# A change to a kernel

A Trainium2 kernel in raw Bass. Each change is traced through the code before it is run; then its result is given, and at the end why.

## The inputs

From the reference program:

~~~python
D_MODEL = 1024
BATCH = 1
SEQ = 1024
DEPTH = 2
GRID_W = 64
Q_BLOCK = 128
HEAD_DIM = 64
EPS = 1e-6
ROPE_THETA = 10000.0
A_HEADS = 8
A_KV_HEADS = 2
A_GROUPS = A_HEADS // A_KV_HEADS
A_Q = A_HEADS * HEAD_DIM
A_KV = A_KV_HEADS * HEAD_DIM
A_OUT = A_Q
B_HEADS = 8
B_NOPE = 64
B_ROPE = 32
B_V = 64
B_Q_LORA = 256
B_KV_LORA = 128
B_OUT = B_HEADS * B_V
C_HEADS = 16
C_KV_HEADS = 4
C_GROUPS = C_HEADS // C_KV_HEADS
C_Q = C_HEADS * HEAD_DIM
C_KV = C_KV_HEADS * HEAD_DIM
WINDOW = 128
EVEN_IN = A_Q + 2 * A_KV + A_OUT + B_Q_LORA + B_KV_LORA + B_ROPE + B_OUT
EVEN_MIX = A_OUT + B_OUT
ODD_IN = C_Q + 2 * C_KV + C_Q
ODD_MIX = C_Q
N_EVEN = (DEPTH + 1) // 2
N_ODD = DEPTH // 2
DEPTH_2 = 1
CHUNK = 64
D_MIX = D_MODEL
D_LRU = D_MIX // 2
LRU_BLOCKS = 8
LRU_BLOCK = D_LRU // LRU_BLOCKS
CONV_WIDTH = 4
LRU_C = 8.0
GLA_HEADS = 4
GLA_DV = (D_MIX - D_LRU) // GLA_HEADS
GLA_DK = GLA_DV // 2
GLA_K = GLA_HEADS * GLA_DK
GLA_V = GLA_HEADS * GLA_DV
GATE_RANK = 16
GATE_TAU = 16.0
def setup_inputs(seed=0):
    out = dict(first_inputs(seed))
    for name, value in second_inputs(seed + 1).items():
        if name != "x":
            out[name + "_2"] = value
    return out
def setup_inputs(seed=0):
    import zlib
    import numpy as np
    out = dict(_drawn_inputs(seed))
    spreads = {}
    factors = {'norm_w': 8.0,
     'a_q_norm': 8.0,
     'a_k_norm': 8.0,
     'b_q_lora_norm': 8.0,
     'b_kv_lora_norm': 8.0,
     'c_sink': 8.0,
     'norm1_2': 2.899,
     'lru_ba_2': 36.326,
     'lru_bi_2': 32.542,
     'gla_b_alpha_2': 8.0,
     'gla_norm_2': 6.818,
     'norm2_2': 4.29,
     'final_norm_2': 7.767,
     'conv_b_2': 3.217}
    for name, (base, spread) in spreads.items():
        noise = np.random.default_rng([zlib.crc32(name.encode()), seed]).standard_normal(out[name].shape)
        drawn = base * np.exp(spread * noise) if base else spread * noise
        out[name] = __import__('jax').numpy.asarray(drawn.astype(out[name].dtype))
    for name, factor in factors.items():
        out[name] = (out[name] * factor).astype(out[name].dtype)
    return out
~~~

## The kernel

This version passes the check below. Parts that the changes do not touch are left out, as marked.

~~~python
from contextlib import ExitStack
import numpy as np
import concourse.bass as bass
from concourse import mybir
F32 = mybir.dt.float32
F32R = mybir.dt.float32r
ALU = mybir.AluOpType
ACT = mybir.ActivationFunctionType
AX_X = mybir.AxisListType.X
P = 128
SEQ = 1024
DM = 1024
TT = SEQ // P
DT = DM // P
HALF = 512
HD = 64
# ... lines 17 to 19 left out
A_HEADS, A_KV = 8, 2
B_HEADS, B_NOPE, B_ROPE = 8, 64, 32
# ... lines 22 to 55 left out
    at = angles(tok, B_ROPE)
# ... lines 57 to 65 left out
    at, where = 0, {}
# ... lines 67 to 73 left out
    def up(self, *key, by=1):
        self.n += by
        self.values[key] = self.n
        return self.sem, by
    def landed(self, *key):
        return self.up(*key, by=16)
    def at(self, *key):
        return self.sem, (1 if self.known is None else self.known[key])
# ... lines 82 to 88 left out
    def up(self, *key):
        return self.chain.up(self.name, *key)
    def at(self, *key):
        return self.chain.at(self.name, *key)
def rows(i, n=P):
    return slice(i * n, (i + 1) * n)
def halves(h):
    return slice(h * HALF, (h + 1) * HALF)
def build(nc, d, where, known):
    pe, act, dve, pool, sp = nc.tensor, nc.scalar, nc.vector, nc.gpsimd, nc.sync
    ctx = ExitStack()
    signals = {}
    def signal(name):
        signals[name] = Signal(ctx.enter_context(nc.semaphore(name)), known[name] if known else None)
        return signals[name]
    BASE = 16512
    def place(name, kb, shape, dt=F32):
        return nc.alloc_sbuf_tensor_at(name, shape, dt, offset=BASE + int(kb * 1024))
# ... lines 107 to 109 left out
    ps = ctx.enter_context(nc.psum_tensor("ps", [P, 8, HALF], F32))
# ... lines 111 to 115 left out
    GS = place("GS", 1.0, [P, 2, DT])
    ONEC = place("ONEC", 1.0625, [P, 1])
    CS = place("CS", 1.09375, [P, DT])
    MS, SR, RC, RC2 = (place(n, 1.125 + 0.03125 * i, [P, TT]) for i, n in enumerate(("MS", "SR", "RC", "RC2")))
# ... lines 120 to 123 left out
    NM, RS, RI, MX, ES = (place(n, 1.53125 + 0.03125 * i, [P, 4]) for i, n in enumerate(("NM", "RS", "RI", "MX", "ES")))
# ... lines 125 to 141 left out
    class Stage:
        def __init__(self, x, squares, high, low):
            self.x, self.sq, self.high, self.low = x, squares, high, low
# ... lines 145 to 147 left out
    class Tile:
        def __init__(self, pieces, kt=DT, m=P, gone="act", after=None):
            self.pieces, self.kt, self.m, self.gone, self.after = pieces, kt, m, gone, after
    tiles = []
    def tile(*args, **more):
        tiles.append(Tile(*args, **more))
        return len(tiles) - 1
    def cols(w, c0, m=P):
        v = w.rearrange("(k p) n -> p k n", p=P)
        return lambda dst: [(dst, v[:, :, c0:c0 + m])]
    w_loaded = [signal("w_loaded0"), signal("w_loaded1")]
    w_high, w_low, w_used = signal("w_high"), signal("w_low"), signal("w_used")
    ev_act, ev_dve = signal("ev_act"), signal("ev_dve")
    def evicted(t):
        return (ev_act if tiles[t].gone == "act" else ev_dve).at(t)
    def sp_weights(t):
        s, w = t % 2, tiles[t]
        if t >= 2:
            sp.wait_ge(*w_low.at(t - 2))
        for value in w.after() if w.after else ():
            sp.wait_ge(*value)
        for dst, src in w.pieces(WR[:, s, 0:w.kt, 0:w.m]):
            sp.dma_start(dst, src).then_inc(*w_loaded[s].landed(t))
    def act_high(t):
        s, w = t % 2, tiles[t]
        act.wait_ge(*w_loaded[s].at(t))
        if t >= 2:
            act.wait_ge(*w_used.at(t - 2))
        act.activation(WH[:, s, 0:w.kt, 0:w.m], WR[:, s, 0:w.kt, 0:w.m], ACT.Copy).then_inc(*w_high.up(t))
    def pool_low(t):
        s, w = t % 2, tiles[t]
        pool.wait_ge(*w_high.at(t))
        pool.tensor_tensor(WL[:, s, 0:w.kt, 0:w.m], WR[:, s, 0:w.kt, 0:w.m], WH[:, s, 0:w.kt, 0:w.m].bitcast(F32),
                           ALU.subtract).then_inc(*w_low.up(t))
    def pe_tile(t, high, low, made=None, beside=None):
        s, w = t % 2, tiles[t]
        pe.wait_ge(*w_low.at(t))
        if t >= 2:
            pe.wait_ge(*evicted(t - 2))
        for k in range(w.kt):
            if made:
                pe.wait_ge(*made(k))
            for n, (wt, x) in enumerate(((WH, high), (WH, low), (WL, high))):
                for h in range(2):
                    last = pe.matmul(ps[0:w.m, 2 * s + h, :], wt[:, s, k, 0:w.m], x[:, k, halves(h)],
                                     start=(k == 0 and n == 0), stop=(k == w.kt - 1 and n == 2))
            if k == w.kt - 1:
                last.then_inc(*w_used.up(t))
            if beside:
                beside(k)
    def act_evict(t, dst, func=ACT.Copy, scale=1.0):
        act.wait_ge(*w_used.at(t))
        act.activation(dst, pair(2 * (t % 2), slice(0, tiles[t].m)), func, scale=scale).then_inc(*ev_act.up(t))
    even_in, odd_in, second_in = d["even_w_in"][0], d["odd_w_in"][0], d["w_in_2"][0]
    EVEN_GATES = [tile(cols(even_in, c0 + i * P)) for i in range(4) for c0 in (E_GA, E_GB)]
    EVEN_QK = [tile(cols(even_in, E_Q + i * P)) for i in range(5)]
    EVEN_V = tile(cols(even_in, E_V))
    EVEN_KR = tile(cols(even_in, E_KR, B_ROPE), m=B_ROPE)
    EVEN_LAT = [tile(cols(even_in, E_CQ + i * P)) for i in range(3)]
    uq = d["b_w_uq"][0].rearrange("(k p) (h e) -> p k h e", p=P, e=B_NOPE + B_ROPE)
    def nope(i):
        def pieces(dst):
            v = dst.rearrange("p k (h e) -> p k h e", h=2)
            return [(v[:, k, :, :], uq[:, k, 2 * i:2 * i + 2, 0:B_NOPE]) for k in range(2)]
        return pieces
    def ropes(i):
        def pieces(dst):
# ... lines 215 to 223 stand in the diff
    ODD_KV = [tile(cols(odd_in, O_K + i * P)) for i in range(4)]
    ODD_OUT = [tile(cols(d["odd_w_out"][0], i * P), gone="dve") for i in range(8)]
    S_LRU = [tile(cols(second_in, S_LX + i * P)) for i in range(4)]
    S_Z16 = tile(cols(second_in, S_Z + 16 - P))
    S_KEY = [tile(cols(second_in, S_K + i * P)) for i in range(2)]
    S_VAL = [tile(cols(second_in, S_V + i * P)) for i in range(4)]
    S_QRY = [tile(cols(second_in, S_Q + i * P)) for i in range(2)]
    S_GATES = [tile(cols(second_in, c0 + i * P)) for c0 in (S_LG, S_G) for i in range(4)]
    S_OUT = [tile(cols(d["w_out_2"][0], i * P), gone="dve") for i in range(8)]
    FFN = [tile(cols(d["w_ffn_in_2"][0], g * D_FF + i * 2 * P + v * P), gone=("act", "dve")[g])
           for i in range(D_FF // (2 * P)) for v in range(2) for g in range(2)]
    def act_tiles(ts, evict, first=False, upto=None):
        if first:
            act_high(ts[0])
        for i, t in enumerate(ts):
            if upto is None or t + 1 <= upto:
                act_high(t + 1)
# ... lines 241 to 244 left out
    def act_square(n, f, buffer=None, gain=1.0, made=sq_made, summed=sq_summed, at=FIRST):
# ... lines 246 to 248 left out
        act.activation(buffer[:, f % 2, :], at.x[:, f, :], ACT.Square, scale=gain).then_inc(*made.up(n, f))
# ... lines 250 to 267 left out
    def dve_spread(n, rc, at=FIRST):
# ... lines 269 to 271 left out
    def pe_spread(n, at=FIRST):
# ... lines 273 to 277 left out
    def dve_normalize(n, gain, shift, turned=None, at=FIRST):
        dve.wait_ge(*spread_turned.at(turned or n))
        for f in range(DT + 1):
# ... lines 281 to 285 left out
            if f:
                p = f - 1
                dve.wait_ge(*n_high.at(n, p))
                dve.scalar_tensor_tensor(at.low[:, p, :], T1[:, p % 2, :], shift[:, p:p + 1] if shift is not None else 0.0,
                                         at.high[:, p, :].bitcast(F32), ALU.add, ALU.subtract).then_inc(*n_low.up(n, p))
    def act_normalize(n, shift, at=FIRST):
        for f in range(DT):
            act.wait_ge(*n_scaled.at(n, f))
            act.activation(at.high[:, f, :], T1[:, f % 2, :], ACT.Identity,
                           bias=shift[:, f:f + 1] if shift is not None else 0.0).then_inc(*n_high.up(n, f))
    m_high, m_low = signal("m_high"), signal("m_low")
    def act_split_mix(n):
        for f in range(DT):
            act.activation(HH[:, f, :], MIX[:, f, :], ACT.Copy).then_inc(*m_high.up(n, f))
    def dve_split_mix(n):
        for f in range(DT):
            dve.wait_ge(*m_high.at(n, f))
            dve.tensor_tensor(HL[:, f, :], MIX[:, f, :], HH[:, f, :].bitcast(F32), ALU.subtract).then_inc(*m_low.up(n, f))
# ... lines 304 to 307 left out
    def act_out_tiles(ts, n, more=None, at=FIRST):
        for f, t in enumerate(ts):
            if f + 1 < DT:
                act_high(t + 1)
# ... lines 312 to 359 left out
        before = two_before(layer, t)
# ... lines 361 to 367 left out
        before = two_before(layer, t)
# ... lines 369 to 391 left out
    def act_mod_columns(layer, t):
        act.wait_ge(*mod_sum.at(layer, t))
        act.activation(MOD[:, 24 * layer + 4 * t:24 * layer + 4 * t + 4], ps[:, 6 + t % 2, 0:4],
                       ACT.Copy).then_inc(*mod_moved.up(layer, t))
# ... lines 396 to 440 left out
    def act_start():
# ... lines 442 to 450 left out
        for f in range(DT):
            act.wait_ge(*x_turned.at(f))
            act.activation(X[:, f, :], pair(2 * (f % 2)), ACT.Copy).then_inc(*x_copied.up(f))
# ... lines 454 to 487 left out
    def dve_modulate():
        for f in range(DT + 1):
# ... lines 490 to 495 left out
            if f:
                p = f - 1
                dve.wait_ge(*n_high.at(0, p))
                dve.tensor_tensor(HL[:, p, :], T1[:, p % 2, :], HH[:, p, :].bitcast(F32), ALU.subtract).then_inc(
                    *n_low.up(0, p))
    def act_modulate():
        act.wait_ge(*mod_made.at(0, "gain"))
        for f in range(DT):
            if f % 2 == 0:
                if f >= 2:
                    act.wait_ge(*n_low.at(0, f - 2))
                act.activation(T1[:, 0, :], XN[:, f, :], ACT.Identity, bias=MOD[:, f:f + 1],
                               scale=GS[:, 0, f:f + 1]).then_inc(*act_scaled.up(f))
# ... lines 509 to 511 left out
            act.activation(HH[:, f, :], T1[:, f % 2, :], ACT.Copy).then_inc(*n_high.up(0, f))
# ... lines 513 to 556 left out
    SWAPA, BLK, SWAPB = place("SWAPA", 43, [P, P]), place("BLK", 43.5, [P, P]), place("SWAPB", 79, [P, P])
    COSB, SINB = place("COSB", 111.5, [P, SEQ]), place("SINB", 115.5, [P, SEQ])
    LAT, SQ2, WDL = place("LAT", 3, [P, 3, SEQ]), place("SQ2", 15, [P, 3, SEQ]), place("WDL", 27, [P, 2, SEQ])
    CQH, CQL = place("CQH", 183.5, [P, 2, SEQ], F32R), place("CQL", 191.5, [P, 2, SEQ], F32R)
    CKH, CKL = place("CKH", 199.5, [P, 1, SEQ], F32R), place("CKL", 203.5, [P, 1, SEQ], F32R)
    tables_in = signal("tables_in")
    rope_mm, rope_turned = signal("rope_pe").steps("mm", "turned")
    rope_copied, rope_sr = signal("rope_act").steps("copied", "sr")
    rope_ms, rope_rc, rope_spread, rope_parts, rope_added, rope_done = signal("rope_dve").steps(
        "ms", "rc", "spread", "parts", "added", "done")
    va_turned, va_copied, krs_high, krs_low = signal("va_turned"), signal("va_copied"), signal("krs_high"), signal("krs_low")
# ... lines 568 to 580 left out
    def act_rope_copy(t, r, gain, rows_=slice(0, P), square=True, G=None):
        g = (G if G is not None else RG0)[rows_, r % 2, :]
        act.wait_ge(*w_used.at(t))
        if not square:
            act.activation(g, pair(2 * (t % 2), rows_), ACT.Copy, scale=gain).then_inc(*ev_act.up(t))
            return
        act.activation(g, pair(2 * (t % 2), rows_), ACT.Copy, scale=gain).then_inc(*rope_copied.up(r))
        act.activation(RSQ[rows_, r % 2, :], pair(2 * (t % 2), rows_), ACT.Square).then_inc(*ev_act.up(t))
    def pe_rope_swap(t, r, swap, rows_=slice(0, P), G=None):
        g = (G if G is not None else RG0)[rows_, r % 2, :]
        pe.wait_ge(*ev_act.at(t))
        for h in range(2):
            last = pe.matmul(ps[rows_, 6 + h, :], swap[rows_, rows_], g[:, halves(h)], start=True, stop=True)
        return last
# ... lines 595 to 609 left out
    def dve_rope_add(r, dst, cos, sin, rows_=slice(0, P), G=None, T2=None):
# ... lines 611 to 614 left out
        dve.tensor_tensor(dst, t2, g, ALU.add).then_inc(*rope_added.up(r))
    def pe_even_proj():
        pe.wait_ge(*tables_in.at(6))
        for j, t in enumerate(EVEN_PROJ):
# ... lines 619 to 625 left out
            if 1 <= j < 6:
# ... lines 627 to 631 left out
                pe_rope_norm(EVEN_QK[r], r).then_inc(*rope_mm.up(r))
            if j == 6:
                pe.wait_ge(*rope_parts.at(4, 0))
                pe_rope_swap(EVEN_KR, 5, SWAPB, slice(0, B_ROPE)).then_inc(*rope_mm.up(5))
                pe.wait_ge(*rope_done.at(4))
                pe.wait_ge(*ev_act.at(EVEN_V))
# ... lines 638 to 643 left out
        for n in range(2):
            pe.wait_ge(*lat_spread.at(n))
            pe.wait_ge(*ev_act.at(EVEN_LAT[2]))
# ... lines 647 to 649 left out
    def pe_latent_sums(c):
        pe.wait_ge(*ev_act.at(EVEN_LAT[c]))
        if c == 0:
            pe.wait_ge(*va_copied.at())
# ... lines 654 to 657 left out
    def act_even_proj():
        act.wait_ge(*qk_gains.at())
        for j, t in enumerate(EVEN_PROJ):
# ... lines 661 to 664 left out
            if j < 5:
# ... lines 666 to 668 left out
                if j >= 2:
                    act.wait_ge(*rope_added.at(j - 2))
# ... lines 671 to 673 left out
            elif j == 6:
                act.wait_ge(*rope_added.at(3))
                act_rope_copy(t, 5, 1.0, slice(0, B_ROPE), square=False)
                act.wait_ge(*rope_added.at(5))
                act.activation(KRS[0:32, :], RWD[0:32, :], ACT.Copy).then_inc(*krs_high.up(0))
                act.activation(KRS[32:64, :], RWD[0:32, :], ACT.Copy).then_inc(*krs_high.up(1))
            else:
                c = j - 7
                act.wait_ge(*w_used.at(t))
                act.activation(LAT[:, c, :], pair(2 * (t % 2)), ACT.Copy).then_inc(*lat_copied.up(c))
                act.activation(SQ2[:, c, :], pair(2 * (t % 2)), ACT.Square).then_inc(*ev_act.up(t))
# ... lines 685 to 687 left out
        for j, hi in enumerate((CQH[:, 0, :], CQH[:, 1, :], CKH[:, 0, :])):
            act.wait_ge(*lat_scaled.at(j))
            act.activation(hi, LAT[:, j, :], ACT.Copy).then_inc(*lat_high.up(j))
# ... lines 691 to 693 left out
    def dve_even_proj():
        dve.wait_ge(*tables_in.at(6))
        for j in range(1, 7):
            if j >= 2:
                r = j - 2
                dve.wait_ge(*rope_turned.at(r))
                dve.wait_ge(*rope_added.at(r))
                dve.tensor_tensor(QKA[:, r, :], QKA[:, r, :], pair(4), ALU.mult).then_inc(*rope_done.up(r))
            if j < 6:
                r = j - 1
                dve.wait_ge(*rope_mm.at(r))
                dve_rope_norm(r)
                if r:
                    dve.wait_ge(*rope_added.at(r - 1))
                dve_rope_add(r, QKA[:, r, :], COSA, SINA)
        dve.wait_ge(*rope_mm.at(5))
        dve.wait_ge(*rope_added.at(4))
        dve_rope_add(5, RWD[0:B_ROPE, :], COSB, SINB, slice(0, B_ROPE))
        dve.wait_ge(*va_turned.at())
        dve.tensor_copy(VA[:, :, :].rearrange("p t n -> p (t n)"), pair(4)).then_inc(*va_copied.up())
        for i in range(2):
            dve.wait_ge(*krs_high.at(i))
            dve.tensor_tensor(KRS[64 + 32 * i:96 + 32 * i, :], RWD[0:32, :], KRS[0:32, :].bitcast(F32),
                              ALU.subtract).then_inc(*krs_low.up(i))
# ... lines 718 to 720 left out
        dve.tensor_tensor(S1[:, :], ps[:, 4, 0:TT], S1[:, :], ALU.add).then_inc(*lat_ms.up("both"))
# ... lines 722 to 731 left out
        for j, (hi, lo, gain) in enumerate(((CQH[:, 0, :], CQL[:, 0, :], col["q_lora"][:, 0:1]),
# ... lines 733 to 739 left out
            dve.tensor_tensor(lo, LAT[:, j, :], hi.bitcast(F32), ALU.subtract).then_inc(*lat_low.up(j))
    s_done, m_done, e_done, ri_done, p_scaled = (signal("s_done"), signal("m_done"), signal("e_done"), signal("ri_done"),
                                                 signal("p_scaled"))
    gated = signal("gated")
    t_done, h_out, l_out, pv_done, ot_done, o2_done = (signal("t_done"), signal("h_out"), signal("l_out"),
                                                       signal("pv_done"), signal("ot_done"), signal("o2_done"))
    q_high, k_high, r_high = signal("q_high"), signal("k_high"), signal("r_high")
    pool_made = signal("pool_made")
    mixed, ri_wide, v_high, v_low, bias_low, *pool_lows = pool_made.steps("mixed", "ri_wide", "v_high", "v_low", "bias_low",
                                                                          "q_low", "k_low", "r_low")
# ... lines 750 to 752 left out
    def pool_in_turn():
        pool.wait_ge(*pool_made.all_so_far())
    N = A_HEADS * TT
    class Dense:
        pass
    A = Dense()
    A.QD1, A.QD2 = place("A_QD1", 3, [P, 2, SEQ], F32R), place("A_QD2", 11, [P, 2, SEQ], F32R)
    A.VS = place("A_VS", 19, [P, 2, TT, P], F32R)
    A.KS = place("A_KS", 27, [P, 2, SEQ], F32R)
    A.OT, A.O2 = place("A_OT", 35, [P, 2, 2 * P]), place("A_O2", 37, [P, 2, 2 * P])
    A.PR = place("A_PR", 143.5, [P, 3, SEQ])
    A.PTH = [place("A_PTH0", 155.5, [P, TT, 2 * P], F32R), place("A_PTH1", 163.5, [P, TT, 2 * P], F32R)]
    A.PTL = [place("A_PTL0", 171.5, [P, TT, 2 * P], F32R), place("A_PTL1", 39, [P, TT, 2 * P], F32R)]
    A.RID = place("A_RID", 179.5, [P, 2, HD])
    A.tag = "A"
    A.q = lambda h: QKA[rows(h % 2, HD), h // 2, :]
    A.mix = lambda h: h // 2
    A.passes = lambda h: ((A.QD1[:, h % 2, :], A.KS[:, h // 4, :]), (A.QD2[:, h % 2, :], A.KS[:, h // 4, :]))
    A.v_of = lambda h: h // 4
    A.v_first = lambda h: h % 4 == 0
    A.values = lambda h: VA[:, :, rows(h // 4, HD)]
    B = Dense()
    QN, KN, QR = place("QN", 143.5, [P, 4, SEQ]), place("KN", 159.5, [P, 4, SEQ]), place("QR", 175.5, [P, 2, SEQ])
    VB = place("VB", 47, [P, TT, B_HEADS * HD])
    B.QD1, B.QD2 = place("B_QD1", 3, [P, 2, SEQ], F32R), place("B_QD2", 11, [P, 2, SEQ], F32R)
    B.VS = place("B_VS", 19, [P, 2, TT, P], F32R)
    B.KS, B.QRS = place("B_KS", 27, [P, 2, SEQ], F32R), place("B_QRS", 35, [P, 2, SEQ], F32R)
    B.OT, B.O2 = place("B_OT", 43, [P, 2, 2 * P]), place("B_O2", 45, [P, 2, 2 * P])
    B.PR = place("B_PR", 183.5, [P, 3, SEQ])
    B.PTH = [place("B_PTH0", 119.5, [P, TT, 2 * P], F32R), place("B_PTH1", 127.5, [P, TT, 2 * P], F32R)]
    B.PTL = [place("B_PTL0", 135.5, [P, TT, 2 * P], F32R), place("B_PTL1", 195.5, [P, TT, 2 * P], F32R)]
    B.RID = place("B_RID", 203.5, [P, 2, HD])
    B.tag = "B"
    B.q = lambda h: QN[rows(h % 2, HD), h // 2, :]
    B.mix = lambda h: 4 + h // 2
    B.passes = lambda h: ((B.QD1[:, h % 2, :], B.KS[:, h % 2, :]), (B.QD2[:, h % 2, :], B.KS[:, h % 2, :]),
                          (B.QRS[:, h % 2, :], KRS[:, :]))
    B.v_of = lambda h: h % 2
    B.v_first = lambda h: True
    B.values = lambda h: VB[:, :, rows(h, HD)]
# ... lines 793 to 795 left out
    def act_query(D, h, piece):
        g, base = D.tag, (h % 2) * HD
        if piece < 2:
            if h >= 2 and piece == 0:
                act.wait_ge(*s_done.at(g, 8 * (h - 2) + 7))
            act.activation(D.QD1[rows(piece, HD), h % 2, :], D.q(h), ACT.Copy).then_inc(*q_high.up(g, h, piece))
        elif piece == 2:
            act.activation(D.KS[base:base + HD, h % 2, :], KN[base:base + HD, h // 2, :], ACT.Copy).then_inc(*k_high.up(g, h))
        else:
            src, at = QR[rows(h % 4, 32), h // 4, :], rope_parts_of(h)[piece - 3]
            act.activation(D.QRS[at:at + 32, h % 2, :], src, ACT.Copy).then_inc(*r_high.up(g, h, piece - 3))
    def rest_query(eng, D, h, piece):
        g, base = D.tag, (h % 2) * HD
        q_low, k_low, r_low = lows(h)
        if piece < 2:
            eng.wait_ge(*q_high.at(g, h, 1))
            eng.tensor_tensor(D.QD2[rows(piece, HD), h % 2, :], D.q(h), D.QD1[base:base + HD, h % 2, :].bitcast(F32),
                              ALU.subtract).then_inc(*q_low.up(g, h, piece))
        elif piece == 2:
            eng.wait_ge(*k_high.at(g, h))
            eng.tensor_tensor(D.KS[HD - base:2 * HD - base, h % 2, :], KN[base:base + HD, h // 2, :],
                              D.KS[base:base + HD, h % 2, :].bitcast(F32), ALU.subtract).then_inc(*k_low.up(g, h))
        else:
            src, parts = QR[rows(h % 4, 32), h // 4, :], rope_parts_of(h)
            at = parts[piece - 1]
            eng.wait_ge(*r_high.at(g, h, 1))
            eng.tensor_tensor(D.QRS[at:at + 32, h % 2, :], src, D.QRS[parts[0]:parts[0] + 32, h % 2, :].bitcast(F32),
                              ALU.subtract).then_inc(*r_low.up(g, h, piece - 3))
    def pool_values(D, h):
        g, v = D.tag, D.VS[:, D.v_of(h), :, :]
        if g == "B" and h >= 2:
            pool.wait_ge(*pv_done.at(g, 4 * (h - 2) + 3))
        if h:
            pool_in_turn()
        pool.tensor_copy(v[:, :, 0:HD], D.values(h)).then_inc(*v_high.up(g, h))
        pool.wait_ge(*v_high.at(g, h))
        pool.tensor_tensor(v[:, :, HD:P], D.values(h), v[:, :, 0:HD].bitcast(F32), ALU.subtract).then_inc(*v_low.up(g, h))
    def pe_dense(D):
        g = D.tag
        for s in range(N + 4):
            if s < N:
                h, q, b = s // 8, s % 8, 2 * (s % 2)
                if q == 0:
                    q_low, k_low, r_low = lows(h)
                    pe.wait_ge(*q_low.at(g, h, 1))
                    if g == "B":
# ... lines 842 to 846 left out
                for n, (qs, ks) in enumerate(passes):
# ... lines 848 to 850 left out
                last.then_inc(*s_done.up(g, s))
            if 2 <= s < N + 2:
                p = s - 2
                pe.wait_ge(*e_done.at(g, p))
                for j in range(2):
                    if p >= 1:
                        pe.wait_ge(*l_out.at(g, p - 1, j))
# ... lines 858 to 860 left out
            if s >= 4:
                p = s - 3 - s % 2
                pg, h = p // 2, p // 8
                if s % 2 == 0:
                    pe.wait_ge(*l_out.at(g, p, 1))
                    if p % 8 == 1 and D.v_first(h):
                        pe.wait_ge(*v_low.at(g, h))
                    if pg >= 2:
                        pe.wait_ge(*o2_done.at(g, pg - 2))
                for k in range(4 * (s % 2), 4 * (s % 2) + 4):
                    for n, pt in enumerate((D.PTH, D.PTL)):
                        last = pe.matmul(ps[:, 6 + pg % 2, 0:2 * P], D.VS[:, D.v_of(h), k, :], pt[pg % 2][:, k, :],
                                         start=(k == 0 and n == 0), stop=(k == TT - 1 and n == 1))
                if s % 2 == 1:
                    pe.wait_ge(*ri_wide.at(g, pg))
                    for k in range(2):
                        last = pe.transpose(ps[0:HD, 6 + pg % 2, rows(2 + k)], D.RID[:, k, :], IDENT[:, :])
# ... lines 878 to 885 stand in the diff
                dve.tensor_reduce(NM[:, s % 4:s % 4 + 1], pair(2 * (s % 2)), AX_X, ALU.max, negate=True).then_inc(
                    *m_done.up(g, s))
            if 2 <= s < N + 2:
                p = s - 2
                if p >= 4 and p % 2 == 0:
                    dve.wait_ge(*pv_done.at(g, p // 2 - 2))
                for j in range(2):
                    dve.wait_ge(*h_out.at(g, p, j))
                    at = (slice(0, P), slice(4 * j, 4 * j + 4), rows(p % 2))
                    dve.tensor_tensor(D.PTL[p // 2 % 2][at], ps[:, 4 + j, :].rearrange("p (k n) -> p k n", k=4),
                                      D.PTH[p // 2 % 2][at].bitcast(F32), ALU.subtract).then_inc(*l_out.up(g, p, j))
            if 3 <= s < N + 2 and s % 2 == 1:
# ... lines 898 to 902 left out
                dve.reciprocal(RI[:, c], RS[:, c]).then_inc(*ri_done.up(g, pg))
            if s >= 7 and s % 2 == 1:
                pg = (s - 6) // 2
                h = pg // 4
                o = rows(h % 2, HD)
                mix = MIX[o, D.mix(h), rows(pg % 4, 2 * P)]
                dve.wait_ge(*pv_done.at(g, pg))
                dve.tensor_tensor(mix, ps[0:HD, 6 + pg % 2, 2 * P:4 * P], mix, ALU.mult).then_inc(*gated.up(g, pg))
                dve.wait_ge(*ot_done.at(g, pg))
                if pg >= 2:
# ... lines 913 to 922 stand in the diff
                p = s - 2
                if p >= 4 and p % 2 == 0:
                    act.wait_ge(*pv_done.at(g, p // 2 - 2))
                for j in range(2):
                    act.wait_ge(*t_done.at(g, p, j))
                    act.activation(D.PTH[p // 2 % 2][:, 4 * j:4 * j + 4, rows(p % 2)],
                                   ps[:, 4 + j, :].rearrange("p (k n) -> p k n", k=4), ACT.Copy).then_inc(*h_out.up(g, p, j))
            if s < N:
                act.wait_ge(*m_done.at(g, s))
                if s >= 3:
                    act.wait_ge(*t_done.at(g, s - 3, 1))
                act.activation(D.PR[:, s % 3, :], pair(2 * (s % 2)), ACT.Exp, bias=NM[:, c],
                               accum_out=RS[:, c]).then_inc(*e_done.up(g, s))
            if s >= 6 and s % 2 == 0:
                pg = (s - 5) // 2
                act.wait_ge(*pv_done.at(g, pg))
                if pg >= 2:
                    act.wait_ge(*o2_done.at(g, pg - 2))
                act.activation(D.OT[rows(pg // 4 % 2, HD), pg % 2, :], ps[HD:P, 6 + pg % 2, 0:2 * P],
                               ACT.Copy).then_inc(*ot_done.up(g, pg))
            h = s // 8 + 1
            if h < 8:
# ... lines 945 to 951 stand in the diff
            if 3 <= s < N + 2 and s % 2 == 1:
                pg = (s - 3) // 2
                pool.wait_ge(*ri_done.at(g, pg))
                if pg:
                    pool.wait_ge(*pv_done.at(g, pg - 1))
                pool_in_turn()
                pool.tensor_copy(D.RID[:, :, :], RI[:, 2 * (pg % 2):2 * (pg % 2) + 2].unsqueeze(2).to_broadcast(
                    [P, 2, HD])).then_inc(*ri_wide.up(g, pg))
            if s >= 7 and s % 2 == 1:
                pg = (s - 6) // 2
                h = pg // 4
                o = rows(h % 2, HD)
                mix = MIX[o, D.mix(h), rows(pg % 4, 2 * P)]
                pool.wait_ge(*gated.at(g, pg))
                pool.wait_ge(*o2_done.at(g, pg))
                pool_in_turn()
                pool.tensor_tensor(mix, D.O2[o, pg % 2, :], mix, ALU.mult).then_inc(*mixed.up(g, pg))
            h = s // 8 + 1
            if h < 8:
                for piece in {1: (0,), 2: (1,), 3: (2,), 4: (3,), 5: (4,)}.get(s % 8, ()):
                    if piece < 2 or g == "B":
                        pool_in_turn()
# ... lines 974 to 979 stand in the diff
            act.activation(A.KS[rows(g, HD), g, :], QKA[rows(g, HD), 4, :], ACT.Copy).then_inc(*k_high.up("A", g))
    def dve_a_keys():
        for g in range(A_KV):
            dve.wait_ge(*k_high.at("A", g))
            dve.tensor_tensor(A.KS[rows(1 - g, HD), g, :], QKA[rows(g, HD), 4, :], A.KS[rows(g, HD), g, :].bitcast(F32),
                              ALU.subtract).then_inc(*first_lows[1].up("A", g))
# ... lines 986 to 994 stand in the diff
        pe.wait_ge(*first_lows[1].at("A", 1))
        pe_dense(A)
# ... lines 997 to 1058 stand in the diff
            if r:
                dve.wait_ge(*rope_added.at("B0"))
            dve.tensor_tensor(BT2[:, :], pair(6), SINB[:, :], ALU.mult).then_inc(*rope_parts.up(f"B{r}", 0))
# ... lines 1062 to 1076 stand in the diff
        pool_dense(B)
    def sp_even_out():
        sp.wait_ge(*mixed.at("B", N // 2 - 1))
        sp_weights(EVEN_OUT[0])
        sp.dma_start(X[:, :, :], d["spill"]).then_inc(*x_back.landed(0))
        for f, t in enumerate(EVEN_OUT):
            if f:
                sp_weights(t)
            if f in (2, 4):
                sp_ada(1, 3 + f // 2)
    def pe_even_out():
        pe.wait_ge(*e_done.at("B", N - 1))
        for f, t in enumerate(EVEN_OUT):
# ... lines 1090 to 1094 left out
    def act_even_out():
        act.wait_ge(*mixed.at("B", N // 2 - 1))
        act_high(EVEN_OUT[0])
# ... lines 1098 to 1100 left out
    def pool_even_out():
        pool_in_turn()
        for t in EVEN_OUT:
            pool_low(t)
    def dve_even_out():
        dve.wait_ge(*mixed.at("B", N // 2 - 1))
# ... lines 1107 to 1109 left out
        for f, t in enumerate(EVEN_OUT):
# ... lines 1111 to 1129 left out
    def pe_odd_proj():
        for i, t in enumerate(ODD_PROJ):
            pe_tile(t, HH, HL, made=(lambda k: n_low.at(1, k)) if i == 0 else None)
        for f in range(2):
            pe.wait_ge(*ev_act.at(ODD_KV[2 + f]))
# ... lines 1135 to 1137 left out
    def act_odd_proj():
        act_high(ODD_PROJ[0])
# ... lines 1140 to 1142 left out
        act.activation(SP8[:, 1, :], SP8[:, 0, :], ACT.Exp, scale=-1.0).then_inc(*soft.up("exp"))
        def evict(i, t):
            if i < 8:
                act_evict(t, MIX[:, i, :], ACT.Silu)
            elif i < 16:
                if i == 8:
                    act.wait_ge(*x_spilled.at(1))
                act_evict(t, QC[:, i - 8, :], scale=HD ** -0.5)
            else:
                act_evict(t, (KC, VFC)[(i - 16) // 2][:, i % 2, :])
        act_tiles(ODD_PROJ, evict, upto=ODD_PROJ[-1])
    def pool_odd_proj():
        for t in ODD_PROJ:
            pool_low(t)
    def dve_odd_proj():
# ... lines 1158 to 1160 left out
        dve.tensor_scalar(SP8[:, 2, :], SP8[:, 1, :], 2.0, None, ALU.add).then_inc(*soft.up("two"))
# ... lines 1162 to 1180 left out
        for j, f in enumerate((-LRU_C, -2 * LRU_C, LRU_C)):
# ... lines 1182 to 1190 left out
    C_PTH, C_PTL = place("C_PTH", 183.5, [P, 2, 3, 4, P], F32R), place("C_PTL", 195.5, [P, 2, 3, 4, P], F32R)
# ... lines 1192 to 1298 left out
    def dve_c_low(u):
        low, turned = of_pair(u, C_PTL)
        high, _ = of_pair(u, C_PTH)
        dve.wait_ge(*c_high.at(u))
        dve.tensor_tensor(low, turned, high.bitcast(F32), ALU.subtract).then_inc(*c_low.up(u))
# ... lines 1304 to 1316 left out
    def dve_c_add(g):
# ... lines 1318 to 1320 left out
        for e in range(2):
            high, low = (x.rearrange("p (t e n) -> p e t n", t=2, e=2)[:, e]
# ... lines 1323 to 1325 left out
    def dve_attention_c():
        dve.wait_ge(*c_tables.at(2))
        dve.tensor_scalar(NSINK[:, :], SINK[:, :], -1.0, None, ALU.mult).then_inc(*c_sinks.up())
        for r in range(2):
            dve.wait_ge(*c_key_high.at(0, r))
            dve.tensor_tensor(C_KL[rows(r, HD), 0, :], KC[0:HD, 0, :], C_KH[0:HD, 0, :].bitcast(F32),
                              ALU.subtract).then_inc(*c_key_low0.up(0, r))
        for t in range(2):
            dve.wait_ge(*c_query_high.at(t))
            dve.tensor_tensor(C_QL[:, t, :], QC[:, t, :], C_QH[:, t, :].bitcast(F32), ALU.subtract).then_inc(
# ... lines 1336 to 1349 left out
    def act_c_keys(i):
        base = (i % 2) * HD
        for r in range(2):
            act.activation(C_KH[rows(r, HD), i, :], KC[base:base + HD, i // 2, :], ACT.Copy).then_inc(*c_key_high.up(i, r))
    def act_c_query(t):
        if t >= 4:
            act.wait_ge(*c_scored.at(2 * (8 * (t // 2 - 2) + 7) + t % 2, 1))
        act.activation(C_QH[:, t % 4, :], QC[:, t, :], ACT.Copy).then_inc(*c_query_high.up(t))
    def act_c_sinks(i):
# ... lines 1359 to 1361 left out
        act.activation(C_SB[:, :, WIN:WIN + 1], NSINK[:, 4 * i:4 * i + 4].unsqueeze(2), ACT.Copy).then_inc(*c_sink.up(i))
# ... lines 1363 to 1371 left out
    def act_c_high(u):
        high, turned = of_pair(u, C_PTH)
# ... lines 1374 to 1376 left out
        act.activation(high, turned, ACT.Copy).then_inc(*c_high.up(u))
    def act_c_move(g):
        act.wait_ge(*c_summed.at(g))
        act.activation(C_OT[0:HD, :], ps[HD:P, 6, :], ACT.Copy).then_inc(*c_moved.up(g))
# ... lines 1381 to 1402 left out
    def pool_c_values(i):
# ... lines 1404 to 1409 left out
        pool.tensor_tensor(v[:, :, HD:P], VC[:, :, rows(i, HD)], v[:, :, 0:HD].bitcast(F32),
                           ALU.subtract).then_inc(*c_values.up(i))
# ... lines 1412 to 1417 left out
    def pool_c_keys(i):
        base = (i % 2) * HD
        for r in range(2):
            pool.wait_ge(*c_key_high.at(i, 1))
            c_pool_in_turn()
            pool.tensor_tensor(C_KL[rows(r, HD), i, :], KC[base:base + HD, i // 2, :],
                               C_KH[base:base + HD, i, :].bitcast(F32), ALU.subtract).then_inc(*c_key_low.up(i, r))
    def pool_c_query(t):
        pool.wait_ge(*c_query_high.at(t))
        c_pool_in_turn()
        pool.tensor_tensor(C_QL[:, t, :], QC[:, t, :], C_QH[:, t % 4, :].bitcast(F32), ALU.subtract).then_inc(
# ... lines 1429 to 1578 left out
    def pe_log_gates():
        pe.wait_ge(*gla_in.at(1))
        pe.wait_ge(*ev_act.at(S_Z16))
# ... lines 1582 to 1591 left out
    def pe_turn_values(f):
        pe.wait_ge(*ev_act.at(S_VAL[f]))
# ... lines 1594 to 1609 left out
    def pe_output(hd):
        f, hr = hd // 2, rows(hd % 2, HD)
        if hd < 2:
            pe.wait_ge(*state.at(NCH - 1, 1))
            pe.wait_ge(*ev_act.at(S_QRY[1]))
# ... lines 1615 to 1631 left out
    def pe_second_proj():
        def beside(j, k):
            if (j, k) in ((2, 4), (4, 4), (6, 6), (8, 4)):
                pe_recurrent(j // 2 - 1)
            elif (j, k) == (5, 5):
                pe_log_gates()
            elif (j, k) in ((10, 1), (10, 2)):
                pe_turn_keys(k - 1)
            elif (j, k) in ((10, 6), (11, 0), (11, 5), (12, 0)):
                pe_turn_values({(10, 6): 0, (11, 0): 1, (11, 5): 2, (12, 0): 3}[j, k])
            elif 12 <= j <= 14 and 0 <= 8 * (j - 12) + k - 4 < NCH:
                pe_state(8 * (j - 12) + k - 4)
            elif (j, k) in ((14, 5), (14, 7), (17, 0), (17, 1)):
                pe_output({(14, 5): 0, (14, 7): 1, (17, 0): 2, (17, 1): 3}[j, k])
            elif (j, k) in ((15, 4), (15, 5), (17, 6), (17, 7)):
                pe_output_sums({(15, 4): 0, (15, 5): 1, (17, 6): 2, (17, 7): 3}[j, k])
            elif (j, k) in ((16, 4), (16, 5), (18, 5), (18, 6)):
                pe_output_spread({(16, 4): 0, (16, 5): 1, (18, 5): 2, (18, 6): 3}[j, k])
        for j, t in enumerate(S_PROJ):
            pe_tile(t, HH, HL, made=(lambda k: n_low.at(2, k)) if j == 0 else None, beside=lambda k: beside(j, k))
    def act_recurrent(t):
# ... lines 1653 to 1661 left out
        act.activation(E2[:, :], RG[:, :], ACT.Exp, scale=NSP[:, 1, t:t + 1]).then_inc(*lru_e.up(t))
        act.wait_ge(*lru_e.at(t))
        act.activation(RG[:, :], RG[:, :], ACT.Tanh, scale=NSP[:, 2, t:t + 1]).then_inc(*lru_th.up(t))
# ... lines 1665 to 1671 left out
    def act_log_sigmoid(f):
# ... lines 1673 to 1675 left out
        act.activation(T3[f][:, :], T3[f][:, :], ACT.Exp, scale=-1.0).then_inc(*gla_exp.up(f))
        act.wait_ge(*gla_exp.at(f))
        act.activation(T3[f][:, :], T3[f][:, :], ACT.Ln, bias=1.0).then_inc(*gla_ln.up(f))
    def act_decay(f):
        act.wait_ge(*gla_left.at(f))
        end = BC[:, :].rearrange("p (c t) -> p c t", t=CHUNK)[:, :, CHUNK - 1:CHUNK]
        act.activation(DEC[:, f, :].unsqueeze(2), end, ACT.Exp, scale=1.0 / GATE_TAU).then_inc(*gla_dec.up(f))
        act.activation(T3[f][:, :], T3[f][:, :], ACT.Exp, scale=1.0 / GATE_TAU).then_inc(*gla_decay.up(f))
    def act_values(f):
        act.wait_ge(*v_turned.at(f))
        act.activation(VT[:, :, rows(f)], pair(4 + 2 * (f % 2)).rearrange("p (t n) -> p t n", t=TT),
                       ACT.Copy).then_inc(*v_copied.up(f))
# ... lines 1688 to 1695 left out
    def act_mix_high(f):
        act.wait_ge(*gate_mixed.at(f))
        act.activation(HM[:, f, :], MIX[:, f, :], ACT.Copy).then_inc(*m_high.up(2, f))
# ... lines 1699 to 1755 left out
    def dve_conv(t):
        w = col["conv_w"]
        dve.wait_ge(*ev_act.at(S_LRU[t]))
# ... lines 1759 to 1778 left out
    def dve_decay(f):
        dve.wait_ge(*gla_ln.at(f))
        dve.scalar_tensor_tensor(LA[f][:, :], LA[f][:, :], 0.0, T3[f][:, :], ALU.min, ALU.subtract).then_inc(*gla_lg.up(f))
# ... lines 1782 to 1787 left out
        dve.tensor_tensor(T3[f][:, :].rearrange("p (c t) -> p c t", t=CHUNK),
                          chunks[:, :, CHUNK - 1:CHUNK].to_broadcast([P, NCH, CHUNK]), chunks,
                          ALU.subtract).then_inc(*gla_left.up(f))
    def dve_keys(f):
        dve.wait_ge(*ev_act.at(S_KEY[f]))
# ... lines 1793 to 1825 left out
    def dve_mix(f):
        dve.wait_ge(*ev_act.at(S_GATES[f]))
# ... lines 1828 to 1833 left out
        dve.tensor_tensor(LM[:, f, :], MIX[:, f, :], HM[:, f, :].bitcast(F32), ALU.subtract).then_inc(*m_low.up(2, f))
# ... lines 1835 to 1890 left out
        act_out_tiles(S_OUT, 3, at=LAST)
# ... lines 1892 to 1951 left out
    def act_ffn():
        act_high(FFN[0])
        act_normalize(3, None, LAST)
        for i in range(ROUNDS):
            for j in range(4):
# ... lines 1957 to 1960 left out
                if g == 0:
                    act.wait_ge(*w_used.at(t))
                    act.activation(SG[:, v, :], pair(2 * (t % 2)), ACT.Silu).then_inc(*ev_act.up(t))
                    if v == 0:
# ... lines 1965 to 1967 left out
                        act.activation(OWH[:, :, :], OW[:, :, :], ACT.Copy).then_inc(*ow_high.up(i))
                else:
                    act.wait_ge(*ev_dve.at(t))
                    act.activation(AH[:, v, :], AT[:, v, :], ACT.Copy).then_inc(*a_high.up(i, v))
    def pool_ffn():
        pool_low(FFN[0])
        for i in range(ROUNDS):
            for j in range(4):
                if 4 * i + j + 1 < len(FFN):
                    pool_low(FFN[4 * i + j + 1])
                if j == 0:
                    pool.wait_ge(*ow_high.at(i))
                    pool.tensor_tensor(OWL[:, :, :], OW[:, :, :], OWH[:, :, :].bitcast(F32),
                                       ALU.subtract).then_inc(*ow_low.up(i))
    def dve_ffn():
        dve_normalize(3, col["norm2"], None, at=LAST)
        for i in range(ROUNDS):
            for v in range(2):
                t = FFN[4 * i + 2 * v + 1]
                dve.wait_ge(*w_used.at(t))
                dve.wait_ge(*ev_act.at(t - 1))
                dve.tensor_tensor(AT[:, v, :], SG[:, v, :], pair(2 * (t % 2)), ALU.mult).then_inc(*ev_dve.up(t))
                dve.wait_ge(*a_high.at(i, v))
                dve.tensor_tensor(AL[:, v, :], AT[:, v, :], AH[:, v, :].bitcast(F32), ALU.subtract).then_inc(*a_low.up(i, v))
# ... lines 1992 to 2139 left out
~~~

## The check

Each version is built for the chip and then run in the instruction-level simulator with its race detector on. The run must end, and the outputs must be finite and agree with the reference within bounds. A version can fail by a data race, a semaphore race, a deadlock, NaN or inf, wrong values, a read of memory that it has not written, or a refusal by the build. The simulator fills memory that was never written with NaN and refuses most reads of bytes that still belong to an earlier tile.

## Change 1, to the kernel above

~~~diff
--- before.py
+++ after.py
@@ -215,9 +215,10 @@
             v = dst.rearrange("p k (h e) -> p k h e", h=4)
             return [(v[:, k, :, :], uq[:, k, 4 * i:4 * i + 4, B_NOPE:]) for k in range(2)]
         return pieces
-    B_NOPES = [tile(nope(i), kt=2) for i in range(4)]
-    B_ROPES = [tile(ropes(i), kt=2) for i in range(2)]
-    B_KEYS = [tile(cols(d["b_w_uk"][0].rearrange("c h e -> c (h e)"), i * P), kt=1) for i in range(4)]
+    B_PARTS = [("n", 0), ("k", 0), ("r", 0), ("r", 1), ("n", 1), ("k", 1), ("n", 2), ("k", 2), ("n", 3), ("k", 3)]
+    uk = d["b_w_uk"][0].rearrange("c h e -> c (h e)")
+    B_PROJ = [tile(cols(uk, i * P), kt=1) if part == "k" else tile((nope if part == "n" else ropes)(i), kt=2)
+              for part, i in B_PARTS]
     EVEN_OUT = [tile(cols(d["even_w_out"][0], i * P), gone="dve") for i in range(8)]
     ODD_GATES = [tile(cols(odd_in, O_G + i * P)) for i in range(8)]
     ODD_Q = [tile(cols(odd_in, O_Q + i * P)) for i in range(8)]
@@ -878,8 +879,6 @@
                     last.then_inc(*pv_done.up(g, pg))
     def dve_dense(D):
         g = D.tag
-        for piece in (0, 1) if g == "A" else (0, 1, 2, 3, 4):
-            rest_query(dve, D, 0, piece)
         for s in range(N + 6):
             if s < N:
                 dve.wait_ge(*s_done.at(g, s))
@@ -913,10 +912,8 @@
                     dve.wait_ge(*mixed.at(g, pg - 2))
                 dve.tensor_tensor(D.O2[o, pg % 2, :], ps[0:HD, 6 + pg % 2, 0:2 * P], D.OT[o, pg % 2, :],
                                   ALU.add).then_inc(*o2_done.up(g, pg))
-    def act_dense(D):
+    def act_dense(D, beside=None):
         g = D.tag
-        for piece in (0, 1) if g == "A" else (0, 1, 2, 3, 4):
-            act_query(D, 0, piece)
         for s in range(N + 6):
             c = slice(s % 4, s % 4 + 1)
             if 2 <= s < N + 2:
@@ -945,7 +942,9 @@
                 for piece in {1: (0, 1), 3: (2,), 4: (3, 4)}.get(s % 8, ()):
                     if piece < 2 or g == "B":
                         act_query(D, h, piece)
-    def pool_dense(D):
+            if beside:
+                beside(s)
+    def pool_dense(D, beside=None):
         g = D.tag
         pool_values(D, 0)
         for s in range(N + 6):
@@ -974,6 +973,12 @@
                         rest_query(pool, D, h, piece)
                 if s % 8 == 5 and D.v_first(h):
                     pool_values(D, h)
+            if beside:
+                beside(s)
+    UV, UVH, UVL = (place("UV", 75, [P, B_HEADS * HD]), place("UVH", 77, [P, B_HEADS * HD], F32R),
+                    place("UVL", 75, [P, B_HEADS * HD], F32R))
+    uv_in, uv_high, uv_low, vb_done, vb_copied = (signal("uv_in"), signal("uv_high"), signal("uv_low"), signal("vb_done"),
+                                                  signal("vb_copied"))
     def act_a_keys():
         for g in range(A_KV):
             act.wait_ge(*lat_low.at(2))
@@ -986,9 +991,19 @@
     def act_attention_a():
         act.wait_ge(*lat_low.at(2))
         act_a_keys()
-        act_dense(A)
+        for piece in range(2):
+            act_query(A, 0, piece)
+        def beside(s):
+            if s in (16, 18):
+                act_high(B_PROJ[(s - 16) // 2])
+            elif s == 20:
+                act.wait_ge(*uv_in.at())
+                act.activation(UVH[:, :], UV[:, :], ACT.Copy).then_inc(*uv_high.up())
+        act_dense(A, beside)
     def dve_attention_a():
         dve_a_keys()
+        for piece in range(2):
+            rest_query(dve, A, 0, piece)
         dve_dense(A)
     def pe_attention_a():
         pe.wait_ge(*lat_scaled.at(2))
@@ -997,62 +1012,84 @@
     def pool_attention_a():
         pool.wait_ge(*lat_low.at(2))
         pool.wait_ge(*va_copied.at())
-        pool_dense(A)
-    UV, UVH, UVL = (place("UV", 15, [P, B_HEADS * HD]), place("UVH", 17, [P, B_HEADS * HD], F32R),
-                    place("UVL", 19, [P, B_HEADS * HD], F32R))
-    BG, BT2 = place("BG", 3, [P, 2, SEQ]), place("BT2", 11, [P, SEQ])
-    uv_in, uv_high, uv_low, vb_done, vb_copied = (signal("uv_in"), signal("uv_high"), signal("uv_low"), signal("vb_done"),
-                                                  signal("vb_copied"))
-    B_PROJ = B_NOPES + B_ROPES + B_KEYS
+        def beside(s):
+            if s in (18, 20):
+                t = B_PROJ[(s - 18) // 2]
+                pool_in_turn()
+                pool_low(t)
+                pool.wait_ge(*w_low.at(t))
+            elif s == 22:
+                pool.wait_ge(*uv_high.at())
+                pool_in_turn()
+                pool.tensor_tensor(UVL[:, :], UV[:, :], UVH[:, :].bitcast(F32), ALU.subtract).then_inc(*uv_low.up())
+                pool.wait_ge(*uv_low.at())
+        pool_dense(A, beside)
+    BG, BT2 = place("BG", 63, [P, 2, SEQ]), place("BT2", 43, [P, SEQ])
     B_SCALE = (B_NOPE + B_ROPE) ** -0.5
+    VB_AFTER = 4
     def sp_b_proj():
         for t in B_PROJ[:2]:
             sp_weights(t)
-        sp.wait_ge(*s_done.at("A", N - 1))
+        sp.wait_ge(*va_copied.at())
         sp.dma_start(UV[:, :], d["b_w_uv"][0].rearrange("c h e -> c (h e)")).then_inc(*uv_in.landed())
         for t in B_PROJ[2:]:
             sp_weights(t)
+    def pe_b_values(t):
+        if t >= 2:
+            pe.wait_ge(*vb_copied.at(t - 2))
+        else:
+            pe.wait_ge(*l_out.at("A", N - 1, t))
+        for n, (c, w) in enumerate(((CKH, UVH), (CKL, UVH), (CKH, UVL))):
+            last = pe.matmul(ps[:, 4 + t % 2, :], c[:, 0, rows(t)], w[:, :], start=(n == 0), stop=(n == 2))
+        last.then_inc(*vb_done.up(t))
     def pe_b_proj():
         pe.wait_ge(*e_done.at("A", N - 1))
+        pe.wait_ge(*uv_low.at())
         for i, t in enumerate(B_PROJ):
-            high, low = (CQH, CQL) if i < 6 else (CKH, CKL)
+            high, low = (CKH, CKL) if B_PARTS[i][0] == "k" else (CQH, CQL)
             pe_tile(t, high, low)
-            if 5 <= i < 7:
-                r = i - 5
+            if 3 <= i < 5:
+                r = i - 3
                 if r == 0:
                     pe.wait_ge(*o2_done.at("A", N // 2 - 1))
                 else:
                     pe.wait_ge(*rope_parts.at("B0", 0))
-                pe_rope_swap(B_ROPES[r], r, SWAPB, G=BG).then_inc(*rope_mm.up(f"B{r}"))
-        pe.wait_ge(*uv_low.at())
-        pe.wait_ge(*ev_act.at(B_KEYS[3]))
-        for t in range(TT):
-            if t >= 4:
-                pe.wait_ge(*vb_copied.at(t - 4))
-            for n, (c, w) in enumerate(((CKH, UVH), (CKL, UVH), (CKH, UVL))):
-                last = pe.matmul(ps[:, t % 4, :], c[:, 0, rows(t)], w[:, :], start=(n == 0), stop=(n == 2))
-            last.then_inc(*vb_done.up(t))
+                pe_rope_swap(B_PROJ[2 + r], r, SWAPB, G=BG).then_inc(*rope_mm.up(f"B{r}"))
+            if VB_AFTER <= i < VB_AFTER + 4:
+                pe_b_values(2 * (i - VB_AFTER))
+                pe_b_values(2 * (i - VB_AFTER) + 1)
     def act_b_proj():
-        act_high(B_PROJ[0])
         for i, t in enumerate(B_PROJ):
-            if i + 1 < len(B_PROJ):
+            part, n = B_PARTS[i]
+            if 1 <= i < len(B_PROJ) - 1:
                 act_high(t + 1)
-            if i < 4:
-                act_evict(t, QN[:, i, :], scale=B_SCALE)
-            elif i < 6:
-                act_rope_copy(t, i - 4, B_SCALE, square=False, G=BG)
+            if part == "n":
+                act_evict(t, QN[:, n, :], scale=B_SCALE)
+            elif part == "r":
+                act_rope_copy(t, n, B_SCALE, square=False, G=BG)
             else:
-                act_evict(t, KN[:, i - 6, :])
-        act.wait_ge(*uv_in.at())
-        act.activation(UVH[:, :], UV[:, :], ACT.Copy).then_inc(*uv_high.up())
-        for t in range(TT):
-            act.wait_ge(*vb_done.at(t))
-            act.activation(VB[:, t, :], ps[:, t % 4, :], ACT.Copy).then_inc(*vb_copied.up(t))
+                act_evict(t, KN[:, n, :])
+            if i == 2:
+                act_query(B, 0, 0)
+                act_query(B, 0, 1)
+            elif i == 3:
+                act_query(B, 0, 2)
+            if VB_AFTER <= i < VB_AFTER + 4:
+                for v in range(2 * (i - VB_AFTER), 2 * (i - VB_AFTER) + 2):
+                    act.wait_ge(*vb_done.at(v))
+                    act.activation(VB[:, v, :], ps[:, 4 + v % 2, :], ACT.Copy).then_inc(*vb_copied.up(v))
+            if i == 7:
+                act.wait_ge(*rope_added.at("B0"))
+                act.wait_ge(*mixed.at("A", N // 2 - 1))
+                act_query(B, 0, 3)
+                act_query(B, 0, 4)
     def pool_b_proj():
         pool_in_turn()
-        for t in B_PROJ:
+        for t in B_PROJ[2:]:
             pool_low(t)
     def dve_b_proj():
+        for piece in range(3):
+            rest_query(dve, B, 0, piece)
         for r in range(2):
             g, dst = BG[:, r % 2, :], QR[:, r, :]
             dve.wait_ge(*rope_mm.at(f"B{r}"))
@@ -1062,15 +1099,15 @@
             dve.tensor_tensor(g, g, COSB[:, :], ALU.mult).then_inc(*rope_parts.up(f"B{r}", 1))
             dve.wait_ge(*rope_parts.at(f"B{r}", 1))
             dve.tensor_tensor(dst, BT2[:, :], g, ALU.add).then_inc(*rope_added.up(f"B{r}"))
-        dve.wait_ge(*uv_high.at())
-        dve.tensor_tensor(UVL[:, :], UV[:, :], UVH[:, :].bitcast(F32), ALU.subtract).then_inc(*uv_low.up())
+        for piece in (3, 4):
+            rest_query(dve, B, 0, piece)
     def act_attention_b():
-        act.wait_ge(*uv_low.at())
         act_dense(B)
     def dve_attention_b():
         dve_dense(B)
     def pe_attention_b():
         pe.wait_ge(*vb_copied.at(TT - 1))
+        pe.wait_ge(*ev_act.at(B_PROJ[-1]))
         pe_dense(B)
     def pool_attention_b():
         pool.wait_ge(*vb_copied.at(TT - 1))
~~~

### Trace

1. The diff, in order.
 - Tile list: B_NOPES/B_ROPES/B_KEYS become B_PROJ, in the order n0 k0 r0 r1 n1 k1 n2 k2 n3 k3 (weight slots t%2, banks 0-3).
 - dve_dense/act_dense: the head-0 queries are removed. act_dense and pool_dense gain `beside(s)`.
 - UV moves to 75 KiB, UVH to 77, UVL to 75.
 - Attention A: queries re-added; `beside` splits tiles 0 and 1 and UV.
 - BG moves to 63, BT2 to 43. SP waits va_copied instead of s_done.
 - pe_b_values uses banks 4 and 5 after i = 4..7. ACT, Pool and DVE are rearranged to match.
 - Attention B: the uv_low wait goes; PE gains an ev_act wait.

2. Sizes. UV is 512*4 = 2 KiB: UV and UVL 75-77, UVH 77-79, SWAPB from 79. BG is 8 KiB, 63-71. BT2 is 4 KiB, 43-47. VB is 47-63. These do not collide with each other. UVL lies over UV: `uv_in` orders DMA before ACT, `uv_high` orders ACT's read before Pool, and Pool's subtraction reads and writes the same addresses elementwise. PE reads UVL after `uv_low`.

3. Do weight splits happen once each? ACT: tile 0 at s=16, tile 1 at s=18, then `1 <= i < len(B_PROJ) - 1` gives i=1 to tile 2 up to i=8 to tile 9. Pool: tiles 0 and 1 at s=18 and 20, then `B_PROJ[2:]`. Each once and in tile order. act_high(tile 2) waits w_used(tile 0), produced before ACT's i=1. Pool's additions wait for their own completion, and `pool_in_turn()` precedes them. Operands are SBUF only.

4. Can PE stall at the start? It waits e_done A 63 and `uv_low`, which Pool issues at s=22 after ACT's s=20. The latter needs uv_in, which SP issues after two weight loads and va_copied, none depending on A's end in the printed lines. Closed.

5. Banks. Tile 0 takes two of banks 0-3 after e_done 63; exp 63 itself waited m_done, and its queue predecessors cover the other pair. pe_b_values(0) and (1) wait `l_out.at("A", 63, 0)` and `(…, 1)`; those DVE reads follow h_out on the same bank, so banks 4 and 5 are idle. t=2 waits vb_copied(0), and so on to t=7 waiting vb_copied(5). Banks 6 and 7: swap 0 waits o2_done A 31, swap 1 waits rope_parts B0, the BT2 read. Each group has its own bank, so `start` clears nobody else's bits.

6. Circular wait in the middle? PE i=4: tile n1, then swap 1 waits rope_parts B0. DVE first runs pieces 0-2, needing q_high (ACT i=2) and k_high (ACT i=3); ACT i=3 needs w_used of tile 3, signalled before swap 0. Then rope_mm B0 is issued and DVE proceeds. ACT i=4 waits vb_done(0), (1), which PE issues after swap 1. PE i=5 then waits vb_copied(0). At i=7 ACT waits rope_added B0 and mixed A 31, neither needing later PE work. DVE pieces 3 and 4 wait ACT i=7. No cycle.

7. ACT reads its own output: query piece 0 at i=2 reads QN[:,0], written at i=0. Queue order is not completion. PE tile 2 waits `evicted(t - 2)` = ev_act(tile 0), and ACT at i=2 has waited w_used(tile 2), so the write has completed. Piece 2 at i=3 reads KN[:,0] from i=1 by the same chain. Pieces 3 and 4 read QR after rope_added B0. Closed.

8. Reuse of A's memory. QN 143.5-159.5 covers A_PR and half of PTH0; KN 159.5-175.5 covers PTH0, PTH1 and PTL0. ACT reached s=68, where pg=(68-5)//2=31, and waited pv_done 31, which follows all transposes, l_out and products. KN[:,0] at i=1 is therefore safe. B_QD1 3-11 and B_KS 27-35 cover finished A operands. B_QRS 35-43 covers A_OT, A_O2 and half of PTL1; the O2 reader is Pool, closed by `mixed.at("A", N // 2 - 1)`. BT2 covers PTL1 39-47, whose last reader is PE at pg 31, before o2_done 31 and rope_mm B0.

9. Does moving VB earlier hit QKA or VA, whose addresses are left out? Their last readers are rest_query h=7 (q_low, waited by PE) and pool_values h=4 (v_low, waited by PE). Both precede pv_done 31, so BG at i=2 and VB at i=4 are ordered behind them wherever they lie.

10. Into B. Removed uv_low wait: ACT's head-0 queries no longer write over BG, which is now at 63, and ACT waits rope_added B0 before piece 3. B_PR at 183.5 and B_RID at 203.5 cover CQ and CK, last read by tile 9; ACT's first PR write waits m_done B 0, which follows PE in order. PE waits ev_act(tile 9) before scores reuse banks 0-3, and vb_copied(7) before banks 4 and 5. For h=0 it waits the DVE lows; r_low follows rope_added B1, so BT2 is free before B_OT (43-45) and B_O2 are written, and QR row 1 is complete before h=4.

11. The remaining early write: UV (75-79 with UVH) during or just before A. SP's last waits are w_low of EVEN_LAT[1] and [2] and `va_copied`. DVE issues, after va_copied, `dve.tensor_tensor(KRS[...], RWD[0:32, :], KRS[0:32, :]...)`. If RWD or KRS occupied 75-77, the DMA would race with that read. The placements of RWD, KRS, QKA, VA and the rope scratch are in omitted lines. Any occupant last read before va_copied, such as rope scratch of unit 5, is covered by DVE order plus that signal: dve_rope_add(5)'s rope_added was awaited by ACT before krs_high, though not visibly by the VA copy. UVH at 77 is written by ACT at s=20, well after lat_low(2) and DVE's score work. The deciding line for 75-77 is not printed, and no printed line shows a collision.

12. Weighing. All printed chains close: banks, queries, slots and reused operands each have a wait. The riskiest access is the UV DMA at 75 KiB, guarded by `sp.wait_ge(*va_copied.at())`; that wait covers everything DVE finished before the VA copy but not the two KRS subtractions. With no printed overlap, the forecast is a pass, with a data race as the leading alternative.

Verdict before the run: it passes the check (chance of passing: 69 in 100).

### Result

The version passed the check. It also gave the right result on a Trainium2 chip.

## Why change 1 passed

A near version failed with a data race:

~~~text
RaceCondition: Serialization hazard (Pool instruction with Q7 core 0 reading SBUF partitions 64-79 then Pool instruction with Q7 core 4 reading SBUF partitions 64-79): the earlier instruction is Pool instruction #45 and engine Pool is only synchronized with Pool instructions through #44 when the current instruction issues; two Q7 cores both reading, or both writing, the same 16 SBUF partitions at the same time can corrupt data and hang the Pool engine (seen on trn2 hardware). Make the Pool engine wait for the earlier instruction's completion before it issues the current one.
Earlier instruction:
[cut]
~~~

From that version to this one:

~~~diff
--- before.py
+++ after.py
@@ -1016,8 +1016,10 @@
             if s in (18, 20):
                 t = B_PROJ[(s - 18) // 2]
+                pool_in_turn()
                 pool_low(t)
                 pool.wait_ge(*w_low.at(t))
             elif s == 22:
                 pool.wait_ge(*uv_high.at())
+                pool_in_turn()
                 pool.tensor_tensor(UVL[:, :], UV[:, :], UVH[:, :].bitcast(F32), ALU.subtract).then_inc(*uv_low.up())
                 pool.wait_ge(*uv_low.at())
@@ -1106,4 +1108,5 @@
     def pe_attention_b():
         pe.wait_ge(*vb_copied.at(TT - 1))
+        pe.wait_ge(*ev_act.at(B_PROJ[-1]))
         pe_dense(B)
     def pool_attention_b():
~~~

The easiest place to break was the new Pool work inside attention A. `pool_low` and the `UVL` subtraction start at partition 0, so core 4 serves 64-79. Just before them Pool runs operands starting at 64, where core 0 serves 64-79.

By count, at s=18 h is 3 and piece 1 runs: `rest_query` reads `D.q(h)`, rows 64-127 of `QKA`. Before s=20 and s=22 the last Pool instruction is the `mixed` product of s=19 or s=21 (pg 6 or 7, h=1), also starting at 64. In the passing version `pool_in_turn()` waits for `pool_made` up to that instruction. The waits on `w_low.at(t)` and `uv_low.at()` also order the next Pool instruction, the `RID` copy, behind that work, though it too starts at partition 0 and would not collide.

The near version lacked the two `pool_in_turn()` lines. It also lacked PE's wait on `ev_act.at(B_PROJ[-1])`, which orders the last projection's eviction before the scores reuse its banks and has no part in this message. Its message reports core 0, then core 4, reading 64-79, with Pool synchronized only through #44 while #45 was outstanding. The pair is likely `rest_query` piece 1 and the `pool_low` of s=18. The rule comes from the message; the GPSIMD page adds that consecutive Pool instructions are no barrier between cores.

The trace in hindsight. The forecast was right. Step 3 came nearest to the real risk with "`pool_in_turn()` precedes them", but gave no start partitions or cores, and the last step ranked the UV DMA as riskiest instead.

Step 5 says "rope_parts B0, the BT2 read": that instruction reads banks 6 and 7 through `pair(6)` and writes `BT2`. Step 10 says "CQ and CK, last read by tile 9": tile 9 is k3, which reads CKH and CKL; CQ is last read by tile 8, n3. Neither changes the outcome.

Steps 9 and 11 rest on left-out placements. The pass settles step 11's doubt for the simulator: no race of the UV DMA with the KRS subtractions was reported. The chip run gave the right result but proves no ordering.

To carry over. When Pool instructions are inserted into an existing Pool stream, compare the start partition of each with its neighbours on both sides.
